# A change to a kernel

A Trainium2 kernel in Tile for eight cores. Each change is traced through the code before it is run; then its result is given, and at the end why.

## The inputs

From the reference program:

~~~python
D_MODEL = 2048
BATCH = 1
SEQ = 256
DEPTH = 2
HEAD_DIM = 64
BLOCK = 128
GROUP_WIDTH = D_MODEL // 4
MIX_WIDTH = 4 * GROUP_WIDTH
ROPE_THETA = 10000.0
NEG_INF = -1e30
LN_EPS = 1e-5
RMS_EPS = 1e-5
A_HEADS = GROUP_WIDTH // HEAD_DIM
A_KV_HEADS = 2
SWA_WINDOW = 128
B_HEADS = GROUP_WIDTH // (2 * HEAD_DIM)
B_VDIM = 2 * HEAD_DIM
C_HEADS = GROUP_WIDTH // HEAD_DIM
DILATION_PAIRS = ((128, 1), (512, 4), (2048, 16))
D_HEADS = GROUP_WIDTH // HEAD_DIM
IDX_HEADS = 8
IDX_DIM = 64
DSA_TOPK_MAX = 256
PEER_HEADS = 8
PEER_TOPK = 16
N_KEYS = 128
N_EXPERTS = N_KEYS * N_KEYS
PEER_QDIM = 256
PEER_HALF = PEER_QDIM // 2
PEER_BLOCK = 128
ALPHA = (2 * DEPTH) ** 0.25
BETA = (8 * DEPTH) ** -0.25
VALUE_SLOTS = (2, 5, 8, 11)
IN_WIDTH = sum(IN_SPLITS)
kernel_name = 'hybrid_headgroup_swa_diff_dilated_dsa_peer_deepnorm'
_drawn_inputs = setup_float32
def setup_float32(seed: int = 0) -> dict:
    key = jax.random.key(0)
    ks = jax.random.split(key, 14)
    f = jnp.float32
    offsets = np.concatenate([[0], np.cumsum(IN_SPLITS)])
    col_scale = np.ones((IN_WIDTH,), np.float32)
    for slot in VALUE_SLOTS:
        col_scale[offsets[slot]:offsets[slot + 1]] = BETA
    x = jax.random.normal(ks[0], (BATCH, SEQ, D_MODEL), f)
    w_in = jax.random.normal(ks[1], (DEPTH, D_MODEL, IN_WIDTH), f) * (D_MODEL ** -0.5) * jnp.asarray(col_scale)
    attn_sinks = 0.5 * jax.random.normal(ks[2], (DEPTH, A_HEADS), f)
    diff_lambda = 0.1 * jax.random.normal(ks[3], (DEPTH, 4, HEAD_DIM), f)
    diff_norm_g = 1.0 + 0.02 * jax.random.normal(ks[4], (DEPTH, B_VDIM), f)
    w_out = jax.random.normal(ks[5], (DEPTH, MIX_WIDTH, D_MODEL), f) * (MIX_WIDTH ** -0.5) * BETA
    ln1_g = 1.0 + 0.02 * jax.random.normal(ks[6], (DEPTH, D_MODEL), f)
    ln1_b = 0.02 * jax.random.normal(ks[7], (DEPTH, D_MODEL), f)
    peer_wq = jax.random.normal(ks[8], (DEPTH, D_MODEL, PEER_HEADS * PEER_QDIM), f) * (D_MODEL ** -0.5)
    peer_keys = jax.random.normal(ks[9], (DEPTH, PEER_HEADS, 2, N_KEYS, PEER_HALF), f) * (PEER_HALF ** -0.5)
    peer_u = jax.random.normal(ks[10], (DEPTH, N_EXPERTS, D_MODEL), f) * (D_MODEL ** -0.5)
    peer_v = jax.random.normal(ks[11], (DEPTH, N_EXPERTS, D_MODEL), f) * BETA * (PEER_HEADS ** -0.5)
    ln2_g = 1.0 + 0.02 * jax.random.normal(ks[12], (DEPTH, D_MODEL), f)
    ln2_b = 0.02 * jax.random.normal(ks[13], (DEPTH, D_MODEL), f)
    return {'x': x, 'w_in': w_in, 'attn_sinks': attn_sinks, 'diff_lambda': diff_lambda,
            'diff_norm_g': diff_norm_g, 'w_out': w_out, 'ln1_g': ln1_g, 'ln1_b': ln1_b,
            'peer_wq': peer_wq, 'peer_keys': peer_keys, 'peer_u': peer_u, 'peer_v': peer_v,
            'ln2_g': ln2_g, 'ln2_b': ln2_b}
def setup_float32(seed=0):
    import zlib
    import numpy as np
    out = dict(_drawn_inputs(seed))
    spreads = {}
    factors = {'attn_sinks': 8.0, 'diff_lambda': 5.29, 'diff_norm_g': 7.636}
    for name, (base, spread) in spreads.items():
        noise = np.random.default_rng([zlib.crc32(name.encode()), seed]).standard_normal(out[name].shape)
        drawn = base * np.exp(spread * noise) if base else spread * noise
        out[name] = __import__('jax').numpy.asarray(drawn.astype(out[name].dtype))
    for name, factor in factors.items():
        out[name] = (out[name] * factor).astype(out[name].dtype)
    return out
def setup_inputs():
    return {k: jnp.asarray(v).astype(jnp.bfloat16) for k, v in setup_float32(0).items()}
~~~

## The kernel

This version passes the check below. Parts that the changes do not touch are left out, as marked.

~~~python
import math
import ml_dtypes
import numpy as np
import concourse.bass as bass
from concourse import mybir
BF = mybir.dt.bfloat16
F32 = mybir.dt.float32
U32 = mybir.dt.uint32
AL = mybir.AluOpType
AF = mybir.ActivationFunctionType
AX = mybir.AxisListType
E = mybir.EngineType
GROUPS = [list(range(8))]
DEPTH = 2
ALPHA = (2 * DEPTH) ** 0.25
EPS = 1e-5
NEG = -1e30
MARK = -3e38
SCALE = 0.125
OFF = dict(aq=0, ak=512, av=640, bq=768, bk=1280, bv=1792, cq=2304, ck=2816, cv=3328,
           dq=3840, dk=4352, dv=4416, iq=4480, ik=4992, iw=5056)
TC = 16
def input_shard_spec():
    a = ("core_a", "core_b", "hbm")
    return {
        "peer_u": (None, a, None),
        "peer_v": (None, a, None),
        "peer_wq": (None, None, a),
        "peer_keys": (None, a, None, None, None),
    }
def _tables():
# ... lines 32 to 35 left out
    cos4, sin4 = np.tile(cos, (4, 1)), np.tile(sin, (4, 1))
# ... lines 37 to 52 left out
    iota = np.tile(np.arange(128)[None, :], (128, 1))
    iota16 = np.tile(np.arange(16)[None, :], (128, 1))
# ... lines 55 to 63 left out
def kernel(tc, ins, outs):
# ... lines 65 to 70 left out
    SYNC = mybir.DependencyInfo(mybir.DependencyClass.Sync, mybir.DependencyReason.DATA)
    from contextlib import ExitStack
    with ExitStack() as st:
# ... lines 74 to 78 left out
        banks = {k: [ps.tile([128, 512], F32, name=f"{k}{i}", tag=f"{k}{i}", bufs=1) for i in range(n)] for k, n in (("mm", 4), ("pa", 2), ("pb", 2))}
        turn = dict.fromkeys(banks, 0)
        def pst(name, tag, bufs, dt=F32):
            t = banks[tag][turn[tag] % bufs]
            turn[tag] += 1
            return t if dt == F32 else t[:].bitcast(dt)
        class Ring:
            def __init__(self, pool, bufs):
                self.pool, self.bufs, self.at = pool, bufs, {}
            def tile(self, shape, dt, name, bufs=None):
                n = bufs or self.bufs
                ts, i = self.at.get(name, ([], 0))
                if i < n:
                    ts.append(self.pool.tile(shape, dt, name=f"{name}_{i}", tag=f"{name}_{i}", bufs=1))
                self.at[name] = (ts, i + 1)
                return ts[i % n]
        def mm(name, dt=F32):
            return pst(name, "mm", 4, dt)
        def pa(name, dt=F32):
            return pst(name, "pa", 2, dt)
        def pb(name, dt=F32):
            return pst(name, "pb", 2, dt)
        ctab = cst.tile([128, table.shape[1]], BF, name="ctab_s")
        def C(k):
            return ctab[:, at[k][0]:at[k][1]]
        ident = C("ident")
        n0 = at["iota"][0]
        xt = [cst.tile([128, 8, 8, 32], BF, name=f"xt{h}") for h in range(2)]
        xrow = [wts.tile([128, 2048], BF, name=f"xrow{b}", tag="un", bufs=2) for b in range(2)]
        xown = wts.tile([32, 2048], BF, name="xown", tag="rcv1")
# ... lines 109 to 113 left out
        def big(dst, src, depth=3):
            i = nc.sync.dma_start(out=dst, in_=src)
            if gate[0] is not None:
                tc.add_manual_dep(i.ins, gate[0].ins.name, SYNC, reason="bulk load behind the exchange")
                gate[0] = None
            if len(chain) >= depth:
                tc.add_manual_dep(i.ins, chain[-depth].ins.name, SYNC, reason="bounded prefetch")
            chain.append(i)
        base = cst.tile([128, 1], F32, name="base")
        eps = cst.tile([128, 1], F32, name="eps")
        nc.vector.memset(eps[:], EPS)
        lnrow = cst.tile([128, 128], BF, name="lnrow")
        lnp = cst.tile([128, DEPTH, 4, 16], BF, name="lnp")
        sinks = cst.tile([128, DEPTH, 1], BF, name="sinks")
        lamr = cst.tile([128, DEPTH, 256], BF, name="lamr")
        sgrow = cst.tile([DEPTH, 64], BF, name="sgrow")
        def xk(m):
            return xt[m // 8][:, :, m % 8, :]
        def load_params():
            for l in range(DEPTH):
                for i, k in enumerate(("ln1_g", "ln1_b", "ln2_g", "ln2_b")):
                    r = (l * 4 + i) * 16
                    nc.scalar.dma_start(out=lnrow[r:r + 16, :], in_=ins[k][l].rearrange("(m p) -> m p", p=128))
                nc.gpsimd.dma_start(out=lamr[:, l, :], in_=ins["diff_lambda"][l].rearrange("a b -> (a b)").unsqueeze(0).to_broadcast([128, 256]))
        def load_own():
            for l in range(DEPTH):
                nc.sync.dma_start(out=sinks[:, l, :],
                                  in_=ins["attn_sinks"][l, bass.ds(pid, 1)].unsqueeze(0).to_broadcast([128, 1]))
                nc.sync.dma_start(out=sgrow[l:l + 1, :], in_=ins["diff_norm_g"][l, bass.ds((pid % 2) * 64, 64)].unsqueeze(0))
            nc.sync.dma_start(out=base[:], in_=bdram[bass.ds(pid, 1), :].rearrange("a p -> p a"))
        def load_win(l, defer=None):
            w = {k: wts.tile([128, 16, n], BF, name=f"w{k}", tag=f"w{k}")
                 for k, n in (("2", 128), ("3", 200), ("0", 128), ("1", 128), ("v", 256), ("4", 128), ("5", 128))}
            def ld(k, c, o, n):
                src = w_in[l, :, o:o + n] if isinstance(o, int) else w_in[l, :, bass.ds(o, n)]
                def go():
                    big(w[k][:, :, c:c + n], src.rearrange("(m p) c -> p m c", p=128))
                if defer is None:
                    go()
                else:
                    defer.append(go)
# ... lines 155 to 174 left out
        def load_wout(l):
            wo = wts.tile([128, 2, 2048], BF, name="wo", tag="wo")
            for j, hf, o in ((0, 0, 0), (0, 64, 1024), (1, 0, 512), (1, 64, 1536)):
                big(wo[hf:hf + 64, j, :], w_out[l, bass.ds(pid * 64 + o, 64), :])
            return wo
        def load_wq(l):
            wq = wts.tile([128, 16, 256], BF, name="wq", tag="wo")
            big(wq[:], ins["peer_wq"][l].rearrange("(m p) c -> p m c", p=128))
            return wq
        def load_un(l, j):
            if 2 <= j < 6:
                un = wts.tile([128, 2, 2048], BF, name="uns", tag="slab", bufs=8)
            else:
                un = wts.tile([128, 2, 2048], BF, name="un", tag="un", bufs=2)
            for a in range(2):
                i = 2 * j + a
                big(un[:, a, :], ins["peer_u"][l, i * 128:(i + 1) * 128, :])
            return un
        def load_v(l, s):
            v = wts.tile([128, 16, 256], BF, name="v", tag="slab", bufs=8)
            for a in range(2):
                big(v[:, 8 * a:8 * a + 8, :], ins["peer_v"][l, a * 1024:(a + 1) * 1024, s * 256:(s + 1) * 256].rearrange("(i p) d -> p i d", p=128))
            return v
        def all_gather(dst, src, pattern="R p f -> S p R f"):
            with tc.collective(replica_groups=GROUPS, shared_outs=[dst], sems=1) as cc:
                (recv,) = cc.sems
                inc = cc.remote_dma_broadcast_einops(dst, src, remote_sem=recv, repeat=pattern)
                cc.wait_inc(recv, inc, acquire=[dst])
        def exchange(dsts, srcs, **how):
            with tc.collective(replica_groups=GROUPS, shared_outs=dsts, sems=len(dsts)) as cc:
                sems = list(cc.sems)
                incs = [cc.remote_dma_broadcast_einops(d, a, remote_sem=r, **how) for d, a, r in zip(dsts, srcs, sems)]
                for d, r, n in zip(dsts, sems, incs):
                    cc.wait_inc(r, n, acquire=[d])
        def all_to_all(snd):
            rcv = [wts.tile([128, 8, 256], BF, name=f"rcv{h}", tag=f"rcv{h}") for h in range(2)]
            exchange([r[:] for r in rcv], [a[:].rearrange("p s m t -> p s (m t)") for a in snd], rearrange="R p S f -> S p R f")
            return rcv
        def send_tiles():
            return [wts.tile([128, 8, 8, 32], BF, name=f"snd{h}", tag=f"snd{h}") for h in range(2)]
# ... lines 215 to 217 left out
        xres = cst.tile([128, 16, 32], F32, name="xres")
# ... lines 219 to 230 left out
        ninv = cst.tile([128, 128], BF, name="ninv")
        nc.vector.tensor_scalar(out=ninv[:], in0=C("ones"), scalar1=1.0 / 2048, scalar2=None, op0=AL.mult)
        vinv = cst.tile([128, 128], BF, name="vinv")
        nc.vector.tensor_scalar(out=vinv[:], in0=C("ones"), scalar1=1.0 / 128, scalar2=None, op0=AL.mult)
        neglam = cst.tile([128, DEPTH], F32, name="neglam")
        sgain = cst.tile([64, DEPTH], F32, name="sgain")
        sinkf = cst.tile([128, DEPTH], F32, name="sinkf")
        nsink = cst.tile([128, DEPTH], F32, name="nsink")
        kts = [cst.tile([128, 2, 128], BF, name=f"kt{l}") for l in range(DEPTH)]
        def derive_scalars(S):
            for l in range(DEPTH):
                lam_init = 0.8 - 0.6 * math.exp(-0.3 * l)
                pr = ln.tile([128, 2, 64], F32, name="pr")
                lv = lamr[:, l, :].rearrange("p (a b c) -> p a b c", a=2, b=2)
                yield "DVE", 0.2
                nc.vector.tensor_tensor(out=pr[:], in0=lv[:, :, 0, :], in1=lv[:, :, 1, :], op=AL.mult)
                sm = ln.tile([128, 2], F32, name=f"sm{l}")
                yield "DVE", 0.2
# ... lines 249 to 255 left out
                nc.vector.tensor_copy(out=sinkf[:, l:l + 1], in_=sinks[:, l, :])
                nc.vector.tensor_scalar(out=nsink[:, l:l + 1], in0=sinks[:, l, :], scalar1=-1.0, scalar2=None, op0=AL.mult)
            S.sig("scalars")
        def derive_rows(S):
# ... lines 260 to 270 left out
            for l in range(DEPTH):
                yield "DVE", 0.1
                nc.vector.tensor_scalar(out=sgain[:, l:l + 1], in0=pt[0:64, 640 + l:641 + l], scalar1=0.2 + 0.6 * math.exp(-0.3 * l), scalar2=None, op0=AL.mult)
            S.rel("mm", slot)
            S.sig("rows")
# ... lines 276 to 285 left out
        knt = wts.tile([128, DEPTH, 2, 128], BF, name="knt", tag="rcv0")
        kns = [knt[:, l] for l in range(DEPTH)]
        def late_loads():
            nc.sync.dma_start(out=ctab[:, n0:], in_=cdram[:, n0:])
            for l in range(DEPTH):
                nc.sync.dma_start(out=kns[l], in_=ins["peer_keys"][l, 0].rearrange("s n c -> n s c"))
        blks = [(0, 0, 128), (1, 128, 256)]
        class Weave:
            def __init__(self, t0):
                self.free = {"PE": t0, "ACT": t0, "DVE": t0}
                self.ev, self.chains, self.now, self.closing = {}, [], t0, False
                self.slots = {"mm": 4, "pa": 2, "pb": 2, "rl": 3}
                self.taken = {k: 0 for k in self.slots}
                self.freed = {k: {} for k in self.slots}
            def add(self, gen, low=False):
                c = dict(g=gen, ready=self.now, low=low, need=None)
                self.chains.append(c)
                self.step(c)
            def step(self, c):
                try:
                    c["need"] = next(c["g"])
                except StopIteration:
                    self.chains.remove(c)
            def sig(self, key, extra=0.0):
                self.ev[key] = self.now + 0.15 + extra
            def take(self, tag):
                self.taken[tag] += 1
                return self.taken[tag] - 1
            def rel(self, tag, i):
                self.freed[tag][i] = self.now
            def start(self, c):
                n = c["need"]
                t = max(c["ready"], self.free[n[0]])
                if len(n) > 2 and n[2]:
                    i = self.taken[n[2]] - self.slots[n[2]]
                    if i >= 0:
                        if i not in self.freed[n[2]]:
                            return None
                        t = max(t, self.freed[n[2]][i] + 0.15)
                return t
            def run(self, until=None):
                while self.chains:
                    moved = False
                    for c in list(self.chains):
                        while c in self.chains and c["need"][0] in ("wait", "at"):
                            k, v = c["need"]
                            if k == "wait" and v not in self.ev:
                                break
                            c["ready"] = max(c["ready"], self.ev[v] if k == "wait" else v)
# ... lines 335 to 337 left out
                    for i, c in enumerate(self.chains):
                        if c["need"][0] != "wait":
                            t = self.start(c)
                            if t is not None:
                                cand.append((t, i, c))
                    if until is not None and not [c for c in self.chains if not c["low"]]:
                        return
                    if not cand:
# ... lines 346 to 363 left out
        def ut_slab(l, j, out, dve, hold, S=None, wide=False):
            un = pre.pop((l, j))
            ut = wts.tile([128, 16, 256], BF, name="ut", tag="slab", bufs=8)
            left = [4]
            def go():
                pre[(l, j + 6)] = load_un(l, j + 6)
            def evac(mq, pt, tag, slot):
                dst = ut[:, mq * 4:mq * 4 + 4, :].rearrange("p m e -> p (m e)")
                if dve and mq % 2:
                    yield "DVE", 0.6
                    nc.vector.tensor_copy(out=dst, in_=pt[:])
# ... lines 375 to 389 left out
            for mq in range(4):
                tag, mk = ("pa", pa) if mq % 2 or (S and not wide) else ("mm", mm)
                yield "PE", 0.6, tag
                slot = S.take(tag) if S else 0
# ... lines 394 to 402 left out
        def flush(inst):
            if held:
                gate[0] = inst
            while held:
                held.pop(0)()
        def slab(dve=True, hold=None, S=None, wide=False):
            if fills:
                yield from fills.pop(0)[1](dve, hold, S, wide)
        def fill(n, dve=True):
            for _ in range(n):
                for _ in slab(dve):
                    pass
        def queue_ut(l):
            out = []
            target[0] = l
            for j in range(6):
                if (l, j) not in pre:
                    pre[(l, j)] = load_un(l, j)
            for j in range(8):
                fills.append((j, lambda dve, hold, S, wide, j=j: ut_slab(l, j, out, dve, hold, S, wide)))
            return out
        def add_ln(rcv, l, which, last=False):
            S = Weave(0.0)
            z = [ln.tile([128, 8, 32], F32, name=f"z{h}") for h in range(2)]
            zz = [ln.tile([128, 8, 64], BF, name=f"zz{h}") for h in range(2)]
            sv = ln.tile([128, 3, 32], F32, name="sv")
            xo = [ln.tile([128, 8, 32], BF, name=f"xo{h}", bufs=2) for h in range(2)]
            ms = [slice(0, 8), slice(8, 16)]
            stp, ends = [], []
            def bt(a):
                return a.unsqueeze(1).to_broadcast([128, 8, 32])
            def bm(i, h):
                return lnp[:, l, 2 * which + i, ms[h]].unsqueeze(2).to_broadcast([128, 8, 32])
            def square(h):
                yield "ACT", 0.3
                nc.scalar.activation(out=zz[h][:, :, 32:64], in_=z[h][:], func=AF.Square)
                S.sig(f"sq{h}")
            def reduce(h):
# ... lines 441 to 446 left out
                nc.vector.scalar_tensor_tensor(out=z[h][:].rearrange("p m t -> p (m t)"), in0=xres[:, ms[h], :].rearrange("p m t -> p (m t)"),
                                               scalar=ALPHA, in1=zp[:, 0:256], op0=AL.mult, op1=AL.add)
                S.rel("mm", slot)
                S.add(square(h))
# ... lines 451 to 462 left out
            def scale():
                yield "ACT", 0.24
                nc.scalar.activation(out=sv[:, 2, :], in_=sv[:, 2, :], func=AF.Ln, bias=eps[:])
                yield "ACT", 0.24
                nc.scalar.activation(out=sv[:, 2, :], in_=sv[:, 2, :], func=AF.Exp, scale=-0.5)
                S.sig("rstd")
            def apply():
                yield "wait", "st1"
                yield "DVE", 0.5
                nc.vector.tensor_copy(out=sv[:, 0:2, :].rearrange("p a t -> p (a t)"), in_=stp[1][:, 0:64])
                nc.vector.tensor_tensor(out=sv[:, 2, :], in0=sv[:, 0, :], in1=sv[:, 0, :], op=AL.mult)
                nc.vector.tensor_tensor(out=sv[:, 2, :], in0=sv[:, 1, :], in1=sv[:, 2, :], op=AL.subtract)
                S.rel("mm", stp[0])
                S.add(scale())
                for h in range(2):
                    yield "DVE", 0.7
                    nc.vector.tensor_tensor(out=z[h][:], in0=z[h][:], in1=bt(sv[:, 0, :]), op=AL.subtract)
                    nc.vector.tensor_tensor(out=z[h][:], in0=z[h][:], in1=bm(0, h), op=AL.mult)
                yield "wait", "rstd"
                for h in range(2):
                    yield "DVE", 0.7
                    nc.vector.tensor_tensor(out=z[h][:], in0=z[h][:], in1=bt(sv[:, 2, :]), op=AL.mult)
                    nc.vector.tensor_tensor(out=xo[h][:], in0=z[h][:], in1=bm(1, h), op=AL.add)
                ends.append(S.now)
# ... lines 487 to 492 left out
            def slabs():
                while fills:
                    j = fills[0][0]
                    if (target[0], j) not in pre:
                        return
                    if S.now + 2.5 > (ends[0] + 3.8 if ends else 1e9):
                        return
                    yield from slab(True, True, S, True)
# ... lines 501 to 507 left out
        def attention(l, w, wo, wk):
            S = Weave(9.0 if l == 0 else 0.0)
            arrive = {"2": 11.4, "3": 15.9, "4": 21, "5": 25, "0": 28, "1": 31, "vb": 34, "va": 37} if l == 0 else {}
            rp = {}
            mt = [wk.tile([128, 256], BF, name=f"mt{i}", bufs=1) for i in range(2)]
            vd = wk.tile([128, 2, 64], BF, name="vd", bufs=1)
            vs = wk.tile([128, 2, 256], BF, name="vs", bufs=1)
            iw = wk.tile([128, 2, 8], F32, name="iw", bufs=1)
            nsel = wk.tile([128, 384], BF, name="nsel", bufs=1)
            iqa = wts.tile([128, 8, 256], BF, name="iqa", tag="iqa")
            dg = [wts.tile([128, 8, 128], BF, name=f"dg{b}", tag=f"snd{b}") for b in range(2)]
            xtc = wts.tile([128, 16, 8, 32], BF, name="xtc", tag="at")
            for h in range(2):
                nc.vector.tensor_copy(out=xtc[:, 8 * h:8 * h + 8], in_=xt[h][:].rearrange("p r m t -> p m r t"))
            def xc(m, b):
                return xtc[:, m, 4 * b:4 * b + 4, :].rearrange("p r t -> p (r t)")
            def finish(i, pp, slot):
                qb = wk.tile([128, 256], BF, name=f"qb{i}", bufs=1)
                r = wk.tile([128, 256], BF, name=f"rp{i}", bufs=1)
# ... lines 527 to 530 left out
                yield "DVE", 0.33
                nc.vector.tensor_tensor(out=r[:], in0=pp[:, 256:512], in1=C("sin"), op=AL.mult)
                S.rel("mm", slot)
                yield "DVE", 0.2
                nc.vector.tensor_tensor(out=qb[:], in0=qb[:], in1=C("cos"), op=AL.mult)
                yield "DVE", 0.2
                nc.vector.tensor_tensor(out=r[:], in0=qb[:], in1=r[:], op=AL.add)
# ... lines 538 to 542 left out
            def proj(i):
                wt = w[str(i)]
                if str(i) in arrive:
                    yield "at", arrive[str(i)]
                for q in range(4):
                    yield "PE", 0.8, "mm" if q == 0 else None
                    if q == 0:
                        slot, pp = S.take("mm"), mm("pp")
                    for m in range(4 * q, 4 * q + 4):
                        nc.tensor.matmul(pp[:, 0:256], lhsT=wt[:, m, 0:128], rhs=xk(m), start=(m == 0), stop=(m == 15))
                S.add(finish(i, pp, slot))
            def small_values():
                yield "PE", 0.8, "pb"
                slot, pv = S.take("pb"), pb("pv")
                for b in range(2):
                    if b:
                        yield "PE", 0.8
                    for m in range(16):
                        nc.tensor.matmul(pv[:, b * 72:b * 72 + 72], lhsT=xc(m, b), rhs=w["3"][:, m, 128:200], start=(m == 0), stop=(m == 15))
                S.add(small_finish(pv[:, 0:144].rearrange("p (b c) -> p b c", b=2), slot))
            def small_finish(pvv, slot):
                yield "DVE", 0.1
                nc.vector.tensor_scalar(out=iw[:], in0=pvv[:, :, 0:8], scalar1=SCALE * 8 ** -0.5, scalar2=None, op0=AL.mult)
                yield "ACT", 0.16
                nc.scalar.copy(out=vd[:], in_=pvv[:, :, 8:72])
                S.rel("pb", slot)
                S.sig("vd")
                S.add(diags(1))
                S.add(diags(0))
            def diags(b):
                for h in range(8):
                    if h % 3 == 2 or b == 0:
                        yield "ACT", 0.3
                        nc.scalar.activation(out=dg[b][:, h, :], in_=ident, func=AF.Copy, scale=iw[:, b, h:h + 1])
                    else:
                        yield "DVE", 0.17
                        nc.vector.tensor_scalar(out=dg[b][:, h, :], in0=ident, scalar1=iw[:, b, h:h + 1], scalar2=None, op0=AL.mult)
                S.sig(f"dg{b}")
            def values(key, c0):
                if key in arrive:
                    yield "at", arrive[key]
                for b in range(2):
                    for q in range(2):
                        yield "PE", 0.8, "mm" if b == q == 0 else None
                        if b == q == 0:
                            slot, pv = S.take("mm"), mm("pvs")
                        for m in range(8 * q, 8 * q + 8):
                            nc.tensor.matmul(pv[:, b * 128:(b + 1) * 128], lhsT=xc(m, b), rhs=w["v"][:, m, c0:c0 + 128], start=(m == 0), stop=(m == 15))
                S.add(values_finish(key, c0, pv, slot))
            def values_finish(key, c0, pv, slot):
                yield "ACT", 0.27
                nc.scalar.copy(out=vs[:, :, c0:c0 + 128], in_=pv[:, 0:256].rearrange("p (b c) -> p b c", b=2))
                S.rel("mm", slot)
                S.sig(key)
            def project():
                yield from proj(2)
                yield from proj(3)
                yield from small_values()
                S.add(index_scores(*blks[1]))
                for i in (4, 5, 0, 1):
                    yield from proj(i)
                yield from values("vb", 128)
                yield from values("va", 0)
            def index_scores(b, c0, nk):
                per = 512 // nk
                n = 8 // per
                yield "wait", "iqa"
                yield "wait", "rp3"
                yield "PE", 0.15, "mm"
                slot, sc = S.take("mm"), mm("scp")
                mark = nc.tensor.matmul(sc[:, 0:nk], lhsT=ident, rhs=C("causal")[:, c0:c0 + nk], start=True, stop=False)
                for i in range(n):
                    S.add(index_part(sc, b, nk, per, i, slot))
            def index_part(sc, b, nk, per, i, slot):
                yield "PE", 0.3, "pb"
                s1, rps = S.take("pb"), pb("rps")
                for j in range(per):
                    mi = nc.tensor.matmul(rps[:, j * nk:(j + 1) * nk], lhsT=iqa[64:128, per * i + j, b * 128:(b + 1) * 128], rhs=rp[3][64:128, 0:nk], start=True, stop=True)
                if b == 1 and i == 0:
                    flush(mi)
                    S.sig("flushed", 8.0)
# ... lines 624 to 627 left out
                s2, rl = S.take("rl"), wk.tile([128, 512], BF, name="rl", bufs=3)
# ... lines 629 to 646 left out
            def top64(sc, b, c0, nk, slot):
                wrk = wk.tile([128, nk], F32, name=f"wrk{b}", bufs=1)
                src = sc
                for r in range(8):
                    m8 = wk.tile([128, 8], F32, name=f"m8{b}", bufs=2)
# ... lines 652 to 658 left out
                yield "DVE", 0.2
                nc.vector.tensor_scalar(out=nsel[:, c0:c0 + nk], in0=wrk[:, 0:nk], scalar1=-2e38, scalar2=NEG, op0=AL.is_gt, op1=AL.mult)
                S.sig(f"sel{b}")
            def softmax(tg, qt, kt, r0, mask, out, extra=None, cnt=None, sink=False, sub=blks):
# ... lines 663 to 671 left out
                mx = wk.tile([128, 2], F32, name="mx" + tg, bufs=1)
# ... lines 673 to 675 left out
                ng = wk.tile([128, 2], F32, name="ng" + tg, bufs=1)
                bs = slice(sub[0][0], sub[-1][0] + 1)
                yield "DVE", 0.1
                if sink:
                    nc.vector.tensor_scalar(out=ng[:, bs], in0=mx[:, bs], scalar1=-SCALE, scalar2=nsink[:, l:l + 1], op0=AL.mult, op1=AL.min)
                else:
                    nc.vector.tensor_scalar(out=ng[:, bs], in0=mx[:, bs], scalar1=-SCALE, scalar2=None, op0=AL.mult)
                p = wk.tile([128, 384], BF, name="p" + tg, bufs=1)
                sm = wk.tile([128, 2], F32, name="smx" + tg, bufs=1)
# ... lines 685 to 689 left out
                if sink:
                    es = wk.tile([128, 2], F32, name="es", bufs=1)
                    yield "ACT", 0.19
                    nc.scalar.activation(out=es[:], in_=ng[:], func=AF.Exp, bias=sinkf[:, l:l + 1])
                if cnt is not None:
                    p2 = wk.tile([128, 384], BF, name="pc" + tg, bufs=1)
                    for b, c0, nk in sub:
                        yield "DVE", 0.05 + nk / 800
                        nc.vector.scalar_tensor_tensor(out=p2[:, c0:c0 + nk], in0=p[:, c0:c0 + nk], scalar=1.0, in1=cnt[:, c0:c0 + nk],
                                                       op0=AL.mult, op1=AL.mult, accum_out=sm[:, b:b + 1])
                    p = p2
                yield "DVE", 0.1 + (0.1 if sink else 0)
                if sink:
                    nc.vector.tensor_tensor(out=sm[:], in0=sm[:], in1=es[:], op=AL.add)
                rc = wk.tile([128, 2], F32, name="rc" + tg, bufs=1)
                nc.vector.reciprocal(out=rc[:, bs], in_=sm[:, bs])
                out.extend((p, rc))
            def norm(p, rc, sub=blks, act=False):
                for b, c0, nk in sub:
                    if act:
                        yield "ACT", 0.3
                        nc.scalar.activation(out=p[:, c0:c0 + nk], in_=p[:, c0:c0 + nk], func=AF.Copy, scale=rc[:, b:b + 1])
                        continue
                    yield "DVE", 0.18
                    nc.vector.tensor_scalar(out=p[:, c0:c0 + nk], in0=p[:, c0:c0 + nk], scalar1=rc[:, b:b + 1], scalar2=None, op0=AL.mult)
            def ptrans(p, tg, out, js=(0, 1, 2)):
                yield "PE", 0.1 * len(js), "pa"
                slot, pt = S.take("pa"), pa("ptp", BF)
                for j in js:
                    nc.tensor.transpose(pt[:, j * 128:(j + 1) * 128], p[:, j * 128:(j + 1) * 128], ident)
                t = wk.tile([128, 384], BF, name="pts" + tg, bufs=1)
                sl = slice(js[0] * 128, js[-1] * 128 + 128)
                yield "ACT", 0.06 + 0.1 * len(js)
                nc.scalar.copy(out=t[:, sl], in_=pt[:, sl])
                S.rel("pa", slot)
                out.append(t)
            def av(op, r0, nr, t, vv, v0, bb=(0, 1)):
                if 0 in bb:
                    nc.tensor.matmul(op[r0:r0 + nr, 0:128], lhsT=vv[:, 0, v0:v0 + nr], rhs=t[:, 0:128], start=True, stop=True)
                if 1 in bb:
                    nc.tensor.matmul(op[r0:r0 + nr, 128:256], lhsT=vv[:, 0, v0:v0 + nr], rhs=t[:, 128:256], start=True, stop=False)
                    nc.tensor.matmul(op[r0:r0 + nr, 128:256], lhsT=vv[:, 1, v0:v0 + nr], rhs=t[:, 256:384], start=False, stop=True)
            def chain_d(b):
# ... lines 733 to 742 left out
                av(op, 64, 64, ts[0], vd, 0, (b,))
                cs = slice(b * 128, (b + 1) * 128)
                yield "ACT", 0.2
                nc.scalar.copy(out=mt[1][64:128, cs], in_=op[64:128, cs])
# ... lines 747 to 766 left out
            def half_b(i):
# ... lines 768 to 772 left out
                if i == 2:
                    yield "wait", "scalars"
                    yield "DVE", 0.1
                    nc.vector.tensor_scalar(out=rc[:], in0=rc[:], scalar1=neglam[:, l:l + 1], scalar2=None, op0=AL.mult)
                else:
                    yield from norm(p, rc)
                S.sig(f"b{i}")
            def chain_b():
# ... lines 781 to 783 left out
                pd = wk.tile([128, 384], BF, name="pd", bufs=1)
                for b, c0, nk in blks:
                    yield "DVE", 0.05 + nk / 800
                    nc.vector.scalar_tensor_tensor(out=pd[:, c0:c0 + nk], in0=p2[:, c0:c0 + nk], scalar=r2[:, b:b + 1], in1=p1[:, c0:c0 + nk],
                                                   op0=AL.mult, op1=AL.add)
                ts = []
                yield from ptrans(pd, "b", ts)
                yield "wait", "vb"
                yield "PE", 0.4, "mm"
                slot, op = S.take("mm"), mm("opb")
                av(op, 0, 128, ts[0], vs, 128)
                sq = wk.tile([128, 256], BF, name="sq", bufs=1)
                yield "ACT", 0.27
                nc.scalar.activation(out=sq[:], in_=op[:, 0:256], func=AF.Square)
                yield "PE", 0.15
                nc.tensor.matmul(op[:, 256:512], lhsT=vinv[:], rhs=sq[:], start=True, stop=True)
                rs = wk.tile([64, 256], F32, name="rs", bufs=1)
                yield "ACT", 0.4
                nc.scalar.activation(out=rs[:], in_=op[0:64, 256:512], func=AF.Ln, bias=eps[0:64, :])
                yield "ACT", 0.4
                nc.scalar.activation(out=rs[:], in_=rs[:], func=AF.Exp, scale=-0.5)
                yield "wait", "rows"
                yield "DVE", 0.4
                nc.vector.scalar_tensor_tensor(out=mt[1][0:64, :], in0=op[0:64, 0:256], scalar=sgain[:, l:l + 1], in1=rs[:], op0=AL.mult, op1=AL.mult)
                S.rel("mm", slot)
                S.sig("mtb")
            snd = []
            def project_out():
                for k in ("mta", "mtc", "mtb"):
                    yield "wait", k
                def first(mp, yp):
                    def one(q, j):
                        cs = slice((2 * mp + j) * 128, (2 * mp + j + 1) * 128)
                        nc.tensor.matmul(yp[:, j * 256:(j + 1) * 256], lhsT=wo[0][:, q, cs], rhs=mt[q][:], start=(q == 0), stop=(q == 1))
                    one(0, 0)
                    return one
                for mp in range(8):
                    yield "PE", 0.17, "mm"
                    slot, yp = S.take("mm"), mm("yp")
                    S.add(out_rest(mp, first(mp, yp), yp, slot))
            def out_rest(mp, one, yp, slot):
                yield "wait", "mtd1"
                yield "wait", "mtd0"
                if mp:
                    yield "wait", f"yp{mp - 1}"
                else:
                    snd.extend(send_tiles())
                yield "PE", 0.5
                one(1, 0)
                one(0, 1)
                one(1, 1)
                S.sig(f"yp{mp}")
                dst = snd[mp // 4][:, :, 2 * (mp % 4):2 * (mp % 4) + 2, :].rearrange("p s m t -> p m s t")
                src = yp[:].rearrange("p (m s t) -> p m s t", m=2, s=8)
                if mp % 2:
                    yield "DVE", 0.6
                    nc.vector.tensor_copy(out=dst, in_=src)
                else:
                    yield "ACT", 0.48
                    nc.scalar.copy(out=dst, in_=src)
                S.rel("mm", slot)
            def slabs(n):
                yield "wait", "flushed"
                yield "at", 43.0 if l == 0 else 3.0
                for i in range(n):
                    if not fills or S.closing:
                        return
                    j = fills[0][0]
                    if l == 0:
                        yield "at", 43.0 + 3.3 * j
                    if j > 5:
                        yield "wait", f"slab{j - 6}" if l == 0 else "flushed"
                    yield from slab(True, None, S)
            for g in (project(), chain_d(1), chain_d(0), half_b(1), half_b(2), chain_b(),
                      chain_ac("a", 0, sink=True), chain_ac("c", 64, cnt=C("cnt")), project_out()):
                S.add(g)
            S.add(slabs(8), low=True)
            if l == 0:
                S.add(derive_scalars(S))
                S.add(derive_rows(S))
            else:
                S.sig("scalars")
                S.sig("rows")
            S.run(until=True)
            S.closing = True
            while S.chains:
                S.run()
            return all_to_all(snd)
        def peer(l, uts, wq, wk):
            qt = wk.tile([128, 2, 256], BF, name="qt", bufs=1)
            def qproj(s):
                qp = mm("qp")
                for m in range(16):
                    mi = nc.tensor.matmul(qp[:, 0:256], lhsT=wq[:, m, s * 128:(s + 1) * 128], rhs=xk(m), start=(m == 0), stop=(m == 15))
                    if s == 0 and m == 8:
                        flush(mi)
                        gate[0] = mi
                nc.scalar.copy(out=qt[:, s, :], in_=qp[:, 0:256])
            def top16(src, n, vals, idx):
                nc.vector.max(out=vals[:, 0:8], in_=src)
                wt = wk.tile([128, 256], F32, name="wrk")
                nc.vector.match_replace(out=wt[:, 0:n], in_to_replace=vals[:, 0:8], in_values=src, imm_value=MARK)
                nc.vector.max(out=vals[:, 8:16], in_=wt[:, 0:n])
                nc.vector.max_index(out=idx[:, 0:8], in_max=vals[:, 0:8], in_values=src)
                nc.vector.max_index(out=idx[:, 8:16], in_max=vals[:, 8:16], in_values=wt[:, 0:n])
            selas = {}
            io16 = C("iota16")
            ksd = {}
            def key_scores(b):
                sp = mm("ksp")
                for s in range(2):
                    nc.tensor.matmul(sp[:, s * 128:(s + 1) * 128], lhsT=qt[:, s, b * 128:(b + 1) * 128], rhs=kts[l][:, s, :], start=True, stop=True)
                ks = ksd[b] = wk.tile([128, 256], F32, name="ks")
                nc.scalar.copy(out=ks[:], in_=sp[:, 0:256])
            def select(b):
                ks = ksd[b]
                v16 = wk.tile([128, 2, 16], F32, name="v16")
                i16 = wk.tile([128, 2, 16], U32, name="i16")
                c16 = wk.tile([128, 16], F32, name="c16")
                p16 = wk.tile([128, 16], U32, name="p16")
                for s in range(2):
                    top16(ks[:, s * 128:(s + 1) * 128], 128, v16[:, s, :], i16[:, s, :])
                cd = wk.tile([128, 16, 16], F32, name="cd")
                nc.vector.tensor_tensor(out=cd[:], in0=v16[:, 0, :].unsqueeze(2).to_broadcast([128, 16, 16]),
                                        in1=v16[:, 1, :].unsqueeze(1).to_broadcast([128, 16, 16]), op=AL.add)
                top16(cd[:].rearrange("p a b -> p (a b)"), 256, c16, p16)
                ngc = wk.tile([128, 1], F32, name="ngc")
                nc.vector.tensor_scalar(out=ngc[:], in0=c16[:, 0:1], scalar1=-1.0, scalar2=None, op0=AL.mult)
                ge = wk.tile([128, 16], F32, name="ge")
                gs = wk.tile([128, 1], F32, name="gs")
                nc.scalar.activation(out=ge[:], in_=c16[:], func=AF.Exp, bias=ngc[:], accum_out=gs[:])
                selp = wk.tile([128, 3, 16], BF, name="selp")
                ib = wk.tile([128, 2, 16], BF, name="ib")
                nc.vector.tensor_copy(out=ib[:], in_=i16[:])
                ab = wk.tile([128, 2, 16], U32, name="ab")
                nc.vector.tensor_scalar(out=ab[:, 0], in0=p16[:], scalar1=4, scalar2=None, op0=AL.logical_shift_right)
                nc.vector.tensor_scalar(out=ab[:, 1], in0=p16[:], scalar1=15, scalar2=None, op0=AL.bitwise_and)
                abf = wk.tile([128, 2, 16], BF, name="abf")
                nc.vector.tensor_copy(out=abf[:], in_=ab[:])
                oh = wk.tile([128, 2, 16, 16], BF, name="oh16")
                nc.vector.tensor_tensor(out=oh[:].rearrange("p s k j -> p (s k) j"),
                                        in0=abf[:].rearrange("p s k -> p (s k)").unsqueeze(2).to_broadcast([128, 32, 16]),
                                        in1=io16.unsqueeze(1).to_broadcast([128, 32, 16]), op=AL.is_equal)
                nc.vector.tensor_tensor(out=oh[:], in0=oh[:], in1=ib[:].unsqueeze(2).to_broadcast([128, 2, 16, 16]), op=AL.mult)
                sx = wk.tile([128, 32], F32, name="sx")
                nc.vector.tensor_reduce(out=sx[:], in_=oh[:].rearrange("p s k j -> p (s k) j"), axis=AX.X, op=AL.add)
                nc.vector.tensor_copy(out=selp[:, 0:2].rearrange("p s k -> p (s k)"), in_=sx[:])
                gr = wk.tile([128, 1], F32, name="gr")
                nc.vector.reciprocal(out=gr[:], in_=gs[:])
                nc.vector.tensor_scalar(out=selp[:, 2, :], in0=ge[:], scalar1=gr[:], scalar2=None, op0=AL.mult)
                sela = selas[b] = wk.tile([128, 8, 48], BF, name="sela")
                all_gather(sela[:], selp[:].rearrange("p a k -> p (a k)"))
            hh = [wts.tile([128, 8, 256], BF, name=f"hh{q}", tag=f"rcv{q}") for q in range(2)]
            hps = {}
            def hidden(i):
                if i % 2 == 0:
                    if len(uts) <= i // 2:
                        fill(1, dve=False)
                    hps[0] = pa("hp")
                hp, a = hps[0], i % 2
                for m in range(16):
                    nc.tensor.matmul(hp[:, a * 256:(a + 1) * 256], lhsT=uts[i // 2][:, m, a * 128:(a + 1) * 128], rhs=xk(m), start=(m == 0), stop=(m == 15))
                if a:
                    nc.scalar.activation(out=hh[i // 8][:, i % 8 - 1:i % 8 + 1, :].rearrange("p i t -> p (i t)"), in_=hp[:], func=AF.Gelu)
                    vsl.append(load_v(l, i // 2))
                    more(1)
            at_ = wts.tile([128, 2, 16, 128], BF, name="at", tag="at")
            iot = C("iota").rearrange("p (a b) -> p a b", b=2)
            w1a = wts.tile([128, 2, 16, 128], BF, name="w1", tag="wo")
            sTs, gps, vsl, s2s = {}, {}, [], {}
            def stage_sel(b):
                sa = selas[b][:].rearrange("p r (a k) -> p a r k", a=3)
                sp = pb("selt", BF)
                for a in range(3):
                    stg = wk.tile([128, 8, 16], BF, name="stg", bufs=3)
                    nc.vector.tensor_copy(out=stg[:], in_=sa[:, a])
                    nc.tensor.transpose(sp[:, a * 128:(a + 1) * 128], stg[:].rearrange("p r k -> p (r k)"), ident)
                sT = sTs[b] = wk.tile([128, 3, 128], BF, name="sT")
                nc.vector.tensor_scalar(out=sT[:, 0, :], in0=sp[:, 0:128], scalar1=base[:], scalar2=None, op0=AL.subtract)
                nc.vector.tensor_copy(out=sT[:, 2, :], in_=sp[:, 256:384])
                s2 = s2s[b] = wk.tile([128, 128, 2], BF, name="s2")
                nc.vector.tensor_copy(out=s2[:], in_=sp[:, 128:256].unsqueeze(2).to_broadcast([128, 128, 2]))
            def weights(b):
                w1, sT = w1a[:, b], sTs[b]
                for i in range(16):
                    nc.vector.tensor_scalar(out=w1[:, i, :], in0=sT[:, 0, :], scalar1=float(i), scalar2=None, op0=AL.is_equal)
                nc.vector.tensor_tensor(out=w1, in0=w1, in1=sT[:, 2, :].unsqueeze(1).to_broadcast([128, 16, 128]), op=AL.mult)
            def gates(b, c):
                w1, sT = w1a[:, b], sTs[b]
                oh = wk.tile([128, TC, 64, 2], BF, name="oh", bufs=3)
                nc.vector.tensor_tensor(out=oh[:], in0=s2s[b][:, c * TC:(c + 1) * TC, :].unsqueeze(2).to_broadcast([128, TC, 64, 2]),
                                        in1=iot.unsqueeze(1).to_broadcast([128, TC, 64, 2]), op=AL.is_equal)
                if c % 2 == 0:
                    gps[0] = pb("gp")
                gp = gps[0]
                for t in range(TC):
                    tt = (c % 2) * TC + t
                    nc.tensor.matmul(gp[:, tt * 16:(tt + 1) * 16], lhsT=oh[:, t].rearrange("p a b -> p (a b)"), rhs=w1[:, :, c * TC + t], start=True, stop=True)
                if c % 2:
                    sl = slice((c - 1) * TC, (c + 1) * TC)
                    nc.scalar.copy(out=at_[:, b, :, sl], in_=gp[:].rearrange("p (t i) -> p i t", i=16))
            snd = send_tiles()
            def activate(b):
                for q in range(2):
                    isl = slice(8 * q, 8 * q + 8)
                    nc.vector.tensor_tensor(out=at_[:, b, isl, :], in0=at_[:, b, isl, :], in1=hh[q][:, :, b * 128:(b + 1) * 128], op=AL.mult)
            yps = {}
            def combine(b, m):
                if m % 4 == 0:
                    yps[0] = mm("yp")
                yp, k = yps[0], m % 4
                for i in range(16):
                    nc.tensor.matmul(yp[:, k * 128:(k + 1) * 128], lhsT=vsl[m // 2][:, i, (m % 2) * 128:(m % 2 + 1) * 128], rhs=at_[:, b, i, :], start=(i == 0), stop=(i == 15))
                if k == 3:
                    nc.scalar.copy(out=snd[m // 8][:, 4 * b:4 * b + 4, m % 8 - 3:m % 8 + 1, :].rearrange("p s m t -> p m s t"),
                                   in_=yp[:].rearrange("p (m s t) -> p m s t", m=4, s=4))
            def more(n):
                while n and later:
                    later.pop(0)()
                    n -= 1
            qproj(0)
            qproj(1)
            hidden(0)
            key_scores(0)
            key_scores(1)
            hidden(1)
            select(0)
            for i in range(2, 6):
                hidden(i)
            select(1)
            for i in range(6, 8):
                hidden(i)
            stage_sel(0)
            weights(0)
            hidden(8)
            hidden(9)
            for i in range(10, 16):
                if i < 14:
                    gates(0, 2 * (i - 10))
                    gates(0, 2 * (i - 10) + 1)
                if i == 12:
                    stage_sel(1)
                hidden(i)
            weights(1)
            gates(1, 0)
            gates(1, 1)
            activate(0)
            for m in range(16):
                combine(0, m)
                if m % 2 == 0:
                    more(1)
                if m % 2 == 1 and m < 12:
                    gates(1, 2 + m // 2)
            nc.scalar.preload_act_table_set("natural_log_exp_and_others")
            if l + 1 < DEPTH:
                for j in range(2):
                    pre[(l + 1, j)] = load_un(l + 1, j)
            activate(1)
            for m in range(16):
                combine(1, m)
                if m % 2 and m < 8 and l + 1 < DEPTH:
                    pre[(l + 1, 2 + m // 2)] = load_un(l + 1, 2 + m // 2)
            return all_to_all(snd)
        xo = None
        uts = None
        later = []
        for l in range(DEPTH):
            wo = [load_wout(l) if l == 0 else None]
            if l == 0:
                late_loads()
            if l == 0:
                uts = queue_ut(0)
            with tc.sbuf_pool(name=f"wa{l}", bufs=2, reuse_waits="tile") as wpool:
                wk = Ring(wpool, 2)
                rcv = attention(l, win, wo, wk)
            wq = load_wq(l)
            if l + 1 < DEPTH:
                win = load_win(l + 1, later)
            add_ln(rcv, l, 0)
            with tc.sbuf_pool(name=f"wp{l}", bufs=2, reuse_waits="tile") as wpool:
                wk = Ring(wpool, 2)
                rcv = peer(l, uts, wq, wk)
            if l + 1 < DEPTH:
                uts = queue_ut(l + 1)
            xo = add_ln(rcv, l, 1, last=(l + 1 == DEPTH))
        fp = mm("fp", BF)
        for m in range(16):
            q, j = divmod(m, 4)
            nc.tensor.transpose(fp[32 * q:32 * q + 32, j * 128:(j + 1) * 128], xo[m // 8][:, m % 8, :], ident)
        fin = ln.tile([128, 512], BF, name="fin")
        nc.scalar.copy(out=fin[:], in_=fp[:, 0:512])
        fall = wts.tile([128, 8, 512], BF, name="fall", tag="at")
        all_gather(fall[:], fin[:])
        for q in range(4):
            eng = nc.sync if q % 2 else nc.scalar
            eng.dma_start(out=outs[0][0].rearrange("(r t) d -> t r d", t=32)[:, :, q * 512:(q + 1) * 512], in_=fall[32 * q:32 * q + 32])
~~~

## The check

Each version is built for the chip and then run in the instruction-level simulator with its race detector on. The run must end, and the outputs must be finite and agree with the reference within bounds. A version can fail by a data race, a semaphore race, a deadlock, NaN or inf, wrong values, a read of memory that it has not written, or a refusal by the build. The simulator fills memory that was never written with NaN and refuses most reads of bytes that still belong to an earlier tile. Tile gives a tile its slot at its first write; tiles of one tag take their slots in the order in which the code first writes them, while other ready work may be reordered; a deadlock over slots is found when the kernel is built. The race detector takes semaphore waits and drains, with what follows from them, as order. Queue order serves between TensorE's matmuls and transposes, except in the row-tile case below; on another engine it does not order a compute instruction's write after an earlier compute instruction's read, whatever the distance. It also counts as data races, when nothing orders them, two engines on one PSUM bank and 32-partition quadrant, reads included; two matmuls from different row tiles of one tiling mode into one bank and quadrant; and two Pool instructions in which different Q7 cores both read or both write the same 16 partitions, the cores being counted from each operand's start partition. A wait on an engine's compute instruction covers its earlier compute instructions. Most reads of SBUF or PSUM bytes last written under another tensor's name are refused, padding included.

## Change 1, to the kernel above

~~~diff
--- before.py
+++ after.py
@@ -983,10 +983,10 @@
                     sl = slice((c - 1) * TC, (c + 1) * TC)
                     nc.scalar.copy(out=at_[:, b, :, sl], in_=gp[:].rearrange("p (t i) -> p i t", i=16))
             snd = send_tiles()
-            def activate(b):
-                for q in range(2):
-                    isl = slice(8 * q, 8 * q + 8)
-                    nc.vector.tensor_tensor(out=at_[:, b, isl, :], in0=at_[:, b, isl, :], in1=hh[q][:, :, b * 128:(b + 1) * 128], op=AL.mult)
+            def activate(b, i0, i1):
+                q = i0 // 8
+                nc.vector.tensor_tensor(out=at_[:, b, i0:i1, :], in0=at_[:, b, i0:i1, :],
+                                        in1=hh[q][:, i0 - 8 * q:i1 - 8 * q, b * 128:(b + 1) * 128], op=AL.mult)
             yps = {}
             def combine(b, m):
                 if m % 4 == 0:
@@ -1008,37 +1008,37 @@
             key_scores(1)
             hidden(1)
             select(0)
-            for i in range(2, 6):
+            for i in range(2, 8):
                 hidden(i)
             select(1)
-            for i in range(6, 8):
-                hidden(i)
+            hidden(8)
             stage_sel(0)
             weights(0)
-            hidden(8)
             hidden(9)
-            for i in range(10, 16):
-                if i < 14:
-                    gates(0, 2 * (i - 10))
-                    gates(0, 2 * (i - 10) + 1)
-                if i == 12:
-                    stage_sel(1)
+            hidden(10)
+            stage_sel(1)
+            hidden(11)
+            for i in range(12, 16):
+                gates(0, 2 * (i - 12))
+                gates(0, 2 * (i - 12) + 1)
                 hidden(i)
-            weights(1)
-            gates(1, 0)
-            gates(1, 1)
-            activate(0)
+                if i == 14:
+                    weights(1)
+                    activate(0, 0, 8)
+                    activate(0, 8, 14)
+            activate(0, 14, 16)
             for m in range(16):
                 combine(0, m)
                 if m % 2 == 0:
                     more(1)
-                if m % 2 == 1 and m < 12:
-                    gates(1, 2 + m // 2)
+                if 2 <= m < 10:
+                    gates(1, m - 2)
             nc.scalar.preload_act_table_set("natural_log_exp_and_others")
             if l + 1 < DEPTH:
                 for j in range(2):
                     pre[(l + 1, j)] = load_un(l + 1, j)
-            activate(1)
+            activate(1, 0, 8)
+            activate(1, 8, 16)
             for m in range(16):
                 combine(1, m)
                 if m % 2 and m < 8 and l + 1 < DEPTH:
~~~

### Trace

**Step 1. The hunks.**
- Hunk 1: `activate(b)` becomes `activate(b, i0, i1)`. It multiplies rows `i0:i1` of `at_[:, b]` by `hh[i0 // 8]` over all 128 tokens. It touches tag "at" and tags "rcv0"/"rcv1".
- Hunk 2a: `select(1)` moves from after `hidden(5)` to after `hidden(7)`. It touches the `selp` and `sela` rings and one gather.
- Hunk 2b: `hidden(8)` comes before `stage_sel(0)`, and `stage_sel(1)` comes after `hidden(10)`. These use "pb" banks and the rings `stg`, `sT`, `s2`.
- Hunk 2c: the `gates(0, c)` loop runs over i = 12..15 instead of 10..13. `weights(1)`, `activate(0, 0, 8)` and `activate(0, 8, 14)` sit inside at i == 14, and `activate(0, 14, 16)` follows the loop.
- Hunk 2d: `gates(1, m - 2)` runs for m = 2..9. The separate `gates(1, 0)` and `gates(1, 1)` are gone.
- Hunk 2e: `activate(1)` is split into rows 0:8 and 8:16.

**Step 2. Shapes in the new activate.** `hh[q]` is [128, 8, 256].
- (0, 8): q = 0, `hh[0][:, 0:8, ...]`.
- (8, 14): q = 1, `hh[1][:, 0:6, ...]`.
- (14, 16): q = 1, `hh[1][:, 6:8, ...]`.

Each matches the shape of `at_[:, b, i0:i1, :]`, [128, i1-i0, 128]. Both inputs are bf16 in SBUF starting at partition 0, so the operands are legal on VectorE. Rows 0:8, 8:14 and 14:16 cover all 16 rows once.

**Step 3. Is `hh` written before each piece?** `hidden(i)` writes `hh` only when `a` is 1, namely rows `i % 8 - 1:i % 8 + 1`. `hidden(13)` writes `hh[1]` rows 4:6, so rows 0:6 exist by i == 14. Rows 6:8 come from `hidden(15)`, and `activate(0, 14, 16)` follows it. The row split fits the schedule of `hidden`.

**Step 4. The early gathers and staging.** `select(0)` precedes `stage_sel(0)`, and `select(1)` (after `hidden(7)`) precedes `stage_sel(1)` (after `hidden(10)`), so `selas[b]` exists each time. The rings `sela`, `sT` and `s2` have two buffers for two values of b, so block 0's copies survive `stage_sel(1)`. `stg` has three buffers reused across six uses; each one is consumed by its transpose, and Tile orders the reuse.

**Step 5. The "pb" banks.** `stage_sel(0)` takes one bank and `stage_sel(1)` the other. Then `gates(0, 0)` takes the first again and `gates(0, 2)` the second. A `gp` is taken at even c and evacuated at odd c, and no other `pb` call falls between the two in the new order. In the combine loop the pairs are (m = 2, 3), (4, 5), (6, 7), (8, 9), again unbroken. `combine` uses "mm". Dependencies on the fixed bank tiles order each reuse.

**Step 6. The token columns of `at_`, block 0.** `gates(b, c)` covers TC = 16 tokens. Its evacuation happens only at odd c: `sl = slice((c - 1) * TC, (c + 1) * TC)` with `nc.scalar.copy(out=at_[:, b, :, sl], ...)`. It writes all 16 rows of a 32-token strip.
- i = 12: c = 0, 1; columns 0:32.
- i = 13: c = 2, 3; columns 32:64.
- i = 14: c = 4, 5; columns 64:96. Then come `hidden(14)`, `weights(1)`, `activate(0, 0, 8)` and `activate(0, 8, 14)`.
- i = 15: c = 6, 7; columns 96:128.

Question: do the two activates at i == 14 need columns 96:128? Their operand is `at_[:, b, i0:i1, :]`, all 128 columns. The last strip is written one trip later, so the code reads 8 × 32 and 6 × 32 elements per partition before their writer.

**Step 7. Could scheduling put `gates(0, 7)` first?** The copy of `gates(0, 7)` comes later in code and overlaps what the activates read and write, so Tile records it as a write after those accesses and keeps it behind them. Ready-work reordering cannot turn it into the producer. The read occurs before the write on every schedule.

**Step 8. What the bytes hold.** `at_` has tag "at", 2·16·128 bf16 = 8192 bytes per partition. The earlier tile of this tag is `xtc`, 16·8·32 bf16 = 8192 bytes, fully written by the two VectorE copies in `attention(0)`. In layer 0 the new tile's first writes are the ScalarE strips at columns 0:96 of block 0. Columns 96:128 of rows 0..13 were last written under `xtc`. The check refuses most reads of bytes last written under another tensor's name. `activate(0, 0, 8)` meets this first.

**Step 9. What would follow without the refusal.** `gates(0, 7)` would then overwrite columns 96:128 with raw gates. Only rows 14:16 are multiplied afterwards, so rows 0..13 would lack the hidden factor for 32 tokens. That would give wrong values, later than the refused read.

**Step 10. Block 1.** `gates(1, 0)` to `gates(1, 7)` all run by m = 9, and `activate(1, 0, 8)` and `activate(1, 8, 16)` come after the whole loop, so all columns and rows are present. `weights(1)` is issued at i == 14, after `stage_sel(1)` and before `gates(1, 0)`. It writes `w1a[:, 1]`, apart from block 0's `w1a[:, 0]`. This block is sound.

**Step 11. Slots and semaphores.** `hidden(0)`..`hidden(15)` remain in order, so the "slab" allocations from `fill` and `load_v` keep their sequence. The first writes of "at", "wo", "rcv0", "rcv1" and "snd" keep their order among tiles of their own tag. The collectives remain select 0, select 1, then the final exchange, each with its own wait. No printed line forms a new cycle. Some lines of `ut_slab` and `add_ln` are left out, but the diff does not alter them.

**Step 12. Weighing.** One fault stands: the two activates at i == 14 read token columns 96:128 of block 0 before `gates(0, 7)` writes them. It is certain on every schedule. In layer 0 it should surface as a refused read of stale `xtc` bytes, ahead of the wrong values it would also cause. The forecast is G.

Verdict before the run: it reads memory that it has not written, or goes out of bounds (chance of passing: 2 in 100).

### Result

The version read memory that it had not written, or went out of bounds.

~~~text
concourse.bass_interp.WorkerFailure: Worker process crashed during simulation: 1 (exit code 1), 2 (exit code 1), 3 (exit code 1), 4 (exit code 1), 5 (exit code 1), 6 (exit code 1), 7 (exit code 1), 8 (exit code 1)
Worker 1 raised RuntimeError: Attempt to read data for sbuf tensor at_1121 (id: 147) accessed memory that's potentially conflicting with
- xtc_260 (line 519, id: 52)
(The other workers' errors are in this exception's `raised`, and on stderr.)
~~~

## Trying a fix

Steps 6 and 8 found this: `at_1121` is `at_`, and `xtc_260` last wrote its columns 96:128 when `activate(0, 0, 8)` reads them. The repair must place both early pieces after `gates(0, 7)`; before `hidden(15)`, only already written `hh` rows are needed.

~~~diff
--- before.py
+++ after.py
@@ -1022,9 +1022,10 @@
                 gates(0, 2 * (i - 12))
                 gates(0, 2 * (i - 12) + 1)
+                if i == 15:
+                    activate(0, 0, 8)
+                    activate(0, 8, 14)
                 hidden(i)
                 if i == 14:
                     weights(1)
-                    activate(0, 0, 8)
-                    activate(0, 8, 14)
             activate(0, 14, 16)
             for m in range(16):
~~~

At i == 15 both gate calls precede the two activates, so all 128 columns of block 0 hold gates. `hidden(13)` has written `hh[1]` rows 4:6, and rows 6:8 still wait for `hidden(15)` and `activate(0, 14, 16)`. No tile, slot or bank order changes. The remaining risk is a fault in the moved gathers or staging that the refused read hid; steps 4, 5 and 11 make it small. Chance of passing: 91 in 100.

The patched version passed the check.

The run confirms that the refused read is gone and that `weights(1)` can stay at i == 14; the patched version was not run on a chip. The patch cures the fault by putting the producer before its readers. In the code both early activates now follow `gates(0, 6)` and `gates(0, 7)` and still precede `hidden(15)`. No other printed place has the same slip.

## Why change 1 failed

The rule that decides the case is the check's: most reads of bytes last written under another tensor's name are refused, this VectorE read among them. That the read precedes its writer comes from the code. The original kernel was protected by `activate(0)` standing after the whole gate loop.

A chip would be harmed too (not run): the later copy of `gates(0, 7)` leaves raw gates in 32 tokens of rows 0..13, in each layer.

The trace in hindsight. Step 6 decided it, by running the strips trip by trip; step 7 closed the reordering escape, and step 8 named the exact pair in the message.

The patched version passes with the shapes of step 2, the staging and bank order of steps 4 and 5, block 1 of step 10 and the slots of step 11, in the simulator. It also bears out step 3: its early activates read `hh[1]` rows 0:6 before `hidden(15)`, and `hidden(14)` writes no `hh` rows. No run tested these hunks one by one. Step 11 noted left-out lines of `ut_slab` and `add_ln`; the verdict did not rest on them.

To carry over. When a change splits an operation along one axis and moves the pieces earlier among their producers, check the other axis too: here the pieces followed the rows of `hh`, while each still read all token columns, filled strip by strip by `gates`.
